# A change to a kernel

A Trainium2 kernel in raw Bass. Each change is traced through the code before it is run; then its result is given, and at the end why.

## The inputs

From the reference program:

~~~python
D_MODEL = 1024
BATCH = 1
SEQ = 512
DEPTH = 1
D_MIX = 2 * D_MODEL
D_CONV = D_MIX // 2
D_LRU = D_MIX - D_CONV
CONV_GROUPS = 8
LRU_HEADS = 8
LRU_HEAD_DIM = D_LRU // LRU_HEADS
CONV_KERNEL = 31
SHORT_CONV = 4
LRU_C = 8.0
D_IN = 3 * D_CONV + 2 * D_LRU
EPS = 1e-6
N_META = 16
GRID_W = 64
Q_BLOCK = 128
ROPE_THETA = 10000.0
MLA_HEADS = 4
Q_LORA = 256
KV_LORA = 128
NOPE_DIM = 128
ROPE_DIM = 64
V_DIM = 128
QK_DIM = NOPE_DIM + ROPE_DIM
GQA_HEADS = 4
GQA_KV_HEADS = 2
GQA_DIM = 128
AXIAL_HALF = GQA_DIM // 2
MLA_WIDTH = MLA_HEADS * V_DIM
GQA_WIDTH = GQA_HEADS * GQA_DIM
MIX_WIDTH = MLA_WIDTH + GQA_WIDTH
IN_SPLITS = (Q_LORA, KV_LORA, ROPE_DIM, GQA_HEADS * GQA_DIM, GQA_KV_HEADS * GQA_DIM, GQA_KV_HEADS * GQA_DIM)
IN_COLS = sum(IN_SPLITS)
IN_OFFSETS = tuple(int(o) for o in np.cumsum(IN_SPLITS)[:-1])
N_EXPERTS = 32
TOP_K = 4
D_FF = D_MODEL
SWIGLU_LIMIT = 7.0
SWIGLU_ALPHA = 1.702
RMS_EPS = 1e-6
LN_EPS = 1e-5
DEEPNORM_ALPHA = (2.0 * DEPTH) ** 0.25
def setup_inputs(seed=0):
    out = dict(first_inputs(seed))
    for name, value in second_inputs(seed + 1).items():
        if name != "x":
            out[name + "_2"] = value
    return out
def setup_inputs(seed=0):
    import zlib
    import numpy as np
    out = dict(_drawn_inputs(seed))
    spreads = {}
    factors = {'dw_b': 4.444,
     'cln_b': 6.888,
     'pw2_b': 3.803,
     'br': 8.0,
     'bi': 4.67,
     'g_q_a_2': 4.67,
     'g_q_gqa_2': 5.606,
     'g_k_gqa_2': 5.089,
     'b_router_2': 3.538,
     'b_gate_up_2': 8.0,
     'b_down_2': 6.41,
     'ln2_b_2': 2.853}
    for name, (base, spread) in spreads.items():
        noise = np.random.default_rng([zlib.crc32(name.encode()), seed]).standard_normal(out[name].shape)
        drawn = base * np.exp(spread * noise) if base else spread * noise
        out[name] = __import__('jax').numpy.asarray(drawn.astype(out[name].dtype))
    for name, factor in factors.items():
        out[name] = (out[name] * factor).astype(out[name].dtype)
    return out
~~~

## The kernel

This version passes the check below. Parts that the changes do not touch are left out, as marked.

~~~python
from contextlib import ExitStack
import math
import concourse.bass as bass
from concourse import mybir
F32 = mybir.dt.float32
F32R = mybir.dt.float32r
I32 = mybir.dt.int32
U32 = mybir.dt.uint32
ALU = mybir.AluOpType
ACT = mybir.ActivationFunctionType
AX = mybir.AxisListType
P = 128
D = 1024
KD = D // P
T = 512
TC = T // P
META = 16
# ... lines 18 to 23 left out
ALPHA = 2.0 ** 0.25
E = 32
TOPK = 4
# ... lines 27 to 30 left out
NONE = 4096.0
ITEMS = 64
BLOCKS = E * 4
# ... lines 34 to 52 left out
TILE = 2048
# ... lines 54 to 68 left out
SLOTS = 6
CHUNKS = 2 * EXPERT_TILES
SPLITS = 4
PAIRS = CHUNKS // 2
LEAD = SPLITS // 2
# ... lines 74 to 77 left out
class Steps:
    def __init__(self, eng, sem):
        self.eng, self.sem, self.n = eng, sem, 0
    def go(self, ins):
        self.n += 1
        ins.then_inc(self.sem, 1)
    def wait(self):
        self.eng.wait_ge(self.sem, self.n)
    def link(self, ins):
        self.go(ins)
        self.wait()
def program(nc, a, out, h1_dram, y_dram):
    slot_rows = nc.dram_tensor("slot_rows", (P * BLOCKS, 2), F32, kind="Internal").ap()
    slot_blocks = slot_rows.rearrange("(p b) w -> p b w", b=BLOCKS)
    with ExitStack() as ctx:
        sems = {}
        def sig(name):
            if name not in sems:
                sems[name] = ctx.enter_context(nc.semaphore(name))
            return sems[name]
        def sb(name, shape, dt=F32):
            return ctx.enter_context(nc.sbuf_tensor(name, shape, dt))
        ps = ctx.enter_context(nc.psum_tensor("ps", [P, 8, 512], F32))
# ... lines 101 to 110 left out
        with nc.sbuf_tensor("arena_head", [P, R_FROM], F32):
            with nc.sbuf_tensor("arena_r", [P, R_TO - R_FROM], F32R) as arena_r:
# ... lines 113 to 122 left out
        def cst(name, lo=0, hi=None, p=P):
            o, n = CONST[name]
            return const[0:p, o + lo:o + (n if hi is None else hi)]
# ... lines 126 to 128 left out
            def take(self, *shape, of=None):
                n = math.prod(shape)
                assert self.at + n <= ARENA, (self.at, n)
                v = arena[:, self.at:self.at + n] if of is None else of[:, self.at - R_FROM:self.at - R_FROM + n]
                self.at += n
                if len(shape) == 2:
                    v = v.rearrange("p (a b) -> p a b", b=shape[1])
                if len(shape) == 3:
                    v = v.rearrange("p (a b c) -> p a b c", b=shape[1], c=shape[2])
                return v
# ... lines 139 to 212 left out
        h1 = h
        h1T = Area(KD * T).take(2, KD, P)
        m3 = Area(0)
        xe = m3.take(D)
        ysb = m3.take(D)
        actv = m3.take(D)
        glu = m3.take(2, T)
        gsig = m3.take(2, T)
        oh = m3.take(TC, P)
        posm = m3.take(TC, E)
        assert m3.at <= AT_H - KD * E
        ext = Area(after_h).take(SLOTS - RING1, TILE)
        m3 = Area(after_h + (SLOTS - RING1) * TILE)
        ln_rows = m3.take(2, D)
        bdown_raw = m3.take(D)
        bdown = m3.take(D, of=arena_r)
        gT = m3.take(T, of=arena_r)
        mk = m3.take(TC * TOPK, E)
        mkt = m3.take(TC * TOPK, E)
        routed = m3.take(TC, E)
        gm4 = m3.take(TC, P)
        gmat = gm4[:, :, 0:E]
        logit = m3.take(TC, E)
        flags = m3.take(E, 3)
        fsum = m3.take(96)
        feq = m3.take(96)
        ftmp = m3.take(96)
        evb = m3.take(2, P)
        elist = m3.take(ITEMS)
# ... lines 242 to 252 stand in the diff
        used = [0]
        def col(name, n=None):
            if name not in cols:
                cols[name] = (used[0], n)
                used[0] += n
                assert used[0] <= 512
            o, n = cols[name]
# ... lines 260 to 262 left out
        x2_ss, unused = col("x2_ss", TC), col("unused", 1)
# ... lines 264 to 268 left out
        o_ss, o_ln, o_rstd = (col(n, 2 * TC) for n in ("o_ss", "o_ln", "o_rstd"))
        ln_ln, ln_rstd = (col(n, TC) for n in ("ln_ln", "ln_rstd"))
        nv0, gsum = col("nv0", TC), col("gsum", TC)
        ev, tv = col("ev", 1), col("tv", 1)
        spare, ln_shift = col("spare", 1), col("ln_shift", TC)
# ... lines 274 to 279 stand in the diff
        row_at = sb("row_at", [P, TC * TOPK], I32)
        bint = sb("bint", [1, ITEMS], I32)
        eint = sb("eint", [1, ITEMS], I32)
        nint = sb("nint", [1, 1], I32)
        def rows_of(t):
            return P if t < TC else META
        BANK_QN = [4 + j for j in range(HM)]
        ONE = cst("one")
        IDENT = cst("ident")
# ... lines 289 to 324 left out
        BIAS_BANK = (4, 5, 6, 2)
        loads_before = [len([n for n in range(N_PHASE1) if n % RING1 == s_]) if s_ < RING1 else 0 for s_ in range(SLOTS)]
        def both_rows(tt, e):
            ident = cst("ident")
            return tt(eo[:], ident[:, bass.ds(e, 1)].to_broadcast([P, P]), ident[:, bass.ds(e + E, 1)].to_broadcast([P, P]),
                      ALU.add).then_inc(sig("eo_ready"), 1)
# ... lines 331 to 372 left out
        def wait_alone(eng, sem, value):
            eng.wait_ge(sig("list_ready"), 1)
            eng.wait_ge(sem, value)
            eng.wait_ge(sig("list_ready"), 2)
        block = ctx.enter_context(nc.Block())
        @block.sync
        def _(sp):
            sp.dma_start(chan[:], a["chan"]).then_inc(sig("chan_in"), 16)
            for k in range(KD):
                sp.dma_start(hT[:, k, :], a["xT"][k * P:(k + 1) * P, :]).then_inc(sig("xT_in"), 16)
            sp.dma_start(const[:], a["const"]).then_inc(sig("const_in"), 16)
            def load(n, dst, src):
                if n >= RING1:
                    sp.wait_ge(*last_use(n - RING1))
                sp.dma_start(dst, src).then_inc(tile_ready[n % RING1], 16)
# ... lines 388 to 402 left out
            for n in range(N_IN2):
                g, kk = n // 2, n % 2
                lo, w = ((0, 448), (448, 512), (960, 512))[g]
                load(T_IN2 + n, tile(T_IN2 + n)[:, 0:4 * w].rearrange("p (k n) -> p k n", k=4),
                     a["w_in_2"][kk * 512:(kk + 1) * 512, lo:lo + w].rearrange("(k p) n -> p k n", p=P))
# ... lines 408 to 413 left out
            def expert_tile(j, e):
                x = ring[:, j % SLOTS, :] if j % SLOTS < RING1 else ext[:, j % SLOTS - RING1, :]
                if j < 8:
                    half, g = j // 4, j % 4
                    src = a["w_gate_up_2"][bass.ds(e, 1), g * 256:(g + 1) * 256, half * D:(half + 1) * D]
                else:
                    src = a["w_down_2"][bass.ds(e, 1), (j - 8) * 256:(j - 7) * 256, :]
                sp.dma_start(x.rearrange("p (k n) -> p k n", k=2), src.rearrange("o (k p) n -> p (o k) n", p=P)).then_inc(tile_ready[j % SLOTS], 16)
            for j in range(EXPERT_TILES):
                if j < RING1:
                    sp.wait_ge(*last_use(max(n for n in range(N_PHASE1) if n % RING1 == j)))
                elif j == RING1:
                    sp.wait_ge(sig("o_used"), TC + 2)
# ... lines 427 to 433 stand in the diff
                for j in range(EXPERT_TILES):
# ... lines 435 to 441 stand in the diff
                sp.wait_ge(sig("out_ready"), t + 1)
                sp.dma_start(out[t * P:(t + 1) * P, :], ybuf[t]).then_inc(sig("out_written"), 16)
            for q in range(2):
                sp.wait_ge(sig("out_ready"), TC + q)
                sp.dma_start(out[T - P:T, q * 512:(q + 1) * 512], ybuf[TC - 1][:, q * 512:(q + 1) * 512]).then_inc(sig("out_written"), 16)
            sp.wait_ge(sig("out_written"), 16 * (TC + 1))
        @block.gpsimd
        def _(pool):
            nc.gpsimd.memset(v[:, :, 0:TAPS - 1], 0.0).then_inc(sig("pads_zero"), 1)
            nc.gpsimd.memset(lxb[:, :, 0:STAPS - 1], 0.0).then_inc(sig("pads_zero"), 1)
            pst = Steps(pool, sig("pool_step"))
            G = nc.gpsimd
            pool.wait_ge(sig("c_act"), 3)
            z_, zz, se = lam_z, rate, nrate
            pst.link(G.tensor_tensor(zz, z_, z_, ALU.mult))
            pst.link(G.memset(se, 1.0 / 21))
            for q in range(19, 0, -2):
                pst.link(G.tensor_tensor(se, se, zz, ALU.mult))
                pst.link(G.tensor_scalar(se, se, 1.0 / q, None, ALU.add))
# ... lines 461 to 464 left out
            G.tensor_scalar(se, zz, -1.0, None, ALU.mult).then_inc(sig("rate"), 1)
            pool.wait_ge(sig("const_in"), 16)
            pool.wait_ge(sig("c_act"), 1)
            for k in range(KD):
                G.tensor_scalar(crep[:, k, :], cst("ones"), c_act[:, k:k + 1], None, ALU.mult).then_inc(sig("crep"), 1)
# ... lines 470 to 472 left out
            pool.wait_ge(sig("slots_made"), 2)
            pool.dma_start(slot_blocks, fill).then_inc(sig("slots_stored"), 16)
            pool.dma_start(slot_s, fill[:, 0, :]).then_inc(sig("slot_s_in"), 16)
            for j in range(KD):
                for q in range(1, FIRST_TAPS[j]):
# ... lines 478 to 481 left out
                    G.tensor_tensor(vc[:, j, :], vc[:, j, :], tap_out[:, at % 4, :], ALU.add).then_inc(sig("tap_added"), 1)
            pool.wait_ge(sig("slots_stored"), 16)
            pool.wait_ge(sig("u_taken"), N_IN)
            pool.dma_start(gate1[:], a["rows"][:, ROWS["gate_b"]:ROWS["gate_b"] + D].partition_broadcast(P)).then_inc(sig("gateb_in"), 16)
            pool.dma_start(x2[:], a["x"].rearrange("(t p) d -> p t d", p=P)).then_inc(sig("xtok_in"), 16)
            pool.wait_ge(sig("pw2_ready"), 2 * N_PW2)
            pool.dma_start(rows1.rearrange("p a b -> p (a b)"),
                           a["rows"][:, ROWS["final_g"]:ROWS["final_g"] + 3 * D].partition_broadcast(P)).then_inc(sig("rows1_in"), 16)
            pool.dma_start(h[0:META, TC, :], a["meta_tokens_2"][:, :]).then_inc(sig("meta_in"), 16)
            def load_rows(dst, name, n, signal):
                pool.dma_start(dst, a["rows"][:, ROWS[name]:ROWS[name] + n].partition_broadcast(P)).then_inc(signal, 16)
# ... lines 493 to 508 left out
            nc.gpsimd.memset(gm4[:, :, 3 * E:], 0.0).then_inc(sig("pads_zero"), 1)
            pool.wait_ge(sig("pads_zero"), 5)
            nc.gpsimd.memset(xe, 0.0).then_inc(sig("pads_zero"), 1)
            for t in range(TC):
                pool.wait_ge(sig("h1_ready"), t + 1)
                pool.dma_start(h1_dram[t * P:(t + 1) * P, :], h1[:, t, :]).then_inc(sig("h1_stored"), 16)
            load_rows(ln_rows[:, 0, :], "ln2_g", D, sig("ln_rows_in"))
            load_rows(ln_rows[:, 1, :], "ln2_b", D, sig("ln_rows_in"))
            pool.wait_ge(sig("pads_zero"), 6)
            pool.wait_ge(sig("h1_stored"), 16 * TC)
# ... lines 519 to 563 stand in the diff
        @block.tensor
        def _(pe):
            mm = nc.tensor.matmul
            def lru_gates(pe, j):
                b = 4 + 2 * (j % 2)
                pe.wait_ge(sig("xs"), j + 1)
# ... lines 570 to 575 left out
            def channel_mean(pe):
                pe.wait_ge(sig("gates_taken"), 16)
                for k in range(KD):
                    pe.wait_ge(sig("conv"), k + 1)
                    i = nc.tensor.matmul(ps[:, 4, :], cst("mean"), vc[:, k, :], start=(k == 0), stop=(k == KD - 1))
# ... lines 581 to 586 left out
            def attention(pe):
                mm = nc.tensor.matmul
                def scores(u):
# ... lines 590 to 594 left out
                    for lo, hi, bb in ((0, T, b), (T, L, b + 1)):
                        dst = ps[:, bb, 0:hi - lo]
# ... lines 597 to 611 left out
                def weigh(u):
# ... lines 613 to 616 left out
                    for c in range(LC):
# ... lines 618 to 622 left out
                        i = mm(ps[:, 6 + u % 2, 0:P], pT[0:r, u % 2, c * P:(c + 1) * P], val, start=(c == 0), stop=(c == LC - 1))
# ... lines 624 to 632 left out
                    if u + 2 < len(UNITS):
                        scores(u + 2)
                    weigh(u)
            def turn_o(t):
                pe.wait_ge(sig("o_norm"), 2 * (t + 1))
# ... lines 638 to 686 stand in the diff
                        w = split[:, w_, c % SPLITS, :]
                        for q in range(2):
                            m = mm(ps[:, banks + q, :], lhs[:, x_, k, :], w[:, q * 512:(q + 1) * 512], start=start, stop=stop)
                        return m
                    def pair(p, banks, lhs, k, start, stop):
                        for n_ in range(2):
                            c = 2 * p + n_
                            pe.wait_ge(sig("hi_ready"), i * CHUNKS + (c + 1))
                            product(c, banks, lhs, k + n_, 0, 0, start and n_ == 0, False)
                            product(c, banks, lhs, k + n_, 1, 0, False, False).then_inc(sig("hi_used"), 1)
                        pe.wait_ge(sig("lo_ready"), i * PAIRS + (LEAD + p + 1))
                        product(2 * p, banks, lhs, k, 0, 1, False, False)
                        product(2 * p + 1, banks, lhs, k + 1, 0, 1, False, stop).then_inc(sig("lo_used"), 1)
# ... lines 700 to 705 stand in the diff
                                    pe.wait_ge(sig("eo_ready"), i + 1)
                                for q in range(2):
                                    mm(ps[:, 2 * half + q, :], eo[:], bgu[:, half * D + q * 512:half * D + (q + 1) * 512], start=False, stop=False)
                            if half == 1 and p == 2:
                                pe.wait_ge(sig("act_ready"), i * 2 + 1)
                                turn(actv[:, 0:512], 6).then_inc(sig("at_ps"), 1)
                            pair(4 * half + p, 2 * half, xTs, 2 * p, p == 0, p == 3)
                    pe.wait_ge(sig("y_ready"), i + 1)
                    for p in range(4):
                        if p == 0:
                            pe.wait_ge(sig("at_lo"), i * 2 + 3)
                        if p == 1:
                            pe.wait_ge(sig("act_ready"), i * 2 + 2)
                            turn(actv[:, 512:1024], 6).then_inc(sig("at_ps"), 1)
                            pe.wait_ge(sig("gathered"), i * 16 + 32)
                            turn(xe[:, 0:512], 7).then_inc(sig("xt_ps"), 1)
                            turn(xe[:, 512:1024], 1).then_inc(sig("xt_ps"), 1)
                        if p == 2:
                            pe.wait_ge(sig("at_lo"), i * 2 + 4)
                        pair(8 + p, 4, aTs, 2 * p, p == 0, p == 3)
            pe.wait_ge(sig("const_in"), 16)
            for kk in range(KD):
                pe.wait_ge(sig("xsq"), kk + 1)
                mm(ps[:, 4, :], cst("mean"), rep[:, kk % 2, :], start=(kk == 0), stop=(kk == KD - 1)).then_inc(sig("xsq_summed"), 1)
# ... lines 730 to 749 left out
            for n in range(N_IN):
                if n >= 2:
                    pe.wait_ge(sig("u_taken"), n - 1)
                dst = [ps[:, 2 * (n % 2) + half, :] for half in range(2)]
# ... lines 754 to 824 left out
            def turn_h(i):
# ... lines 826 to 834 left out
                for k in range(KD):
                    dst = ps[:, b, k * META:(k + 1) * META] if t == TC else ps[:, b + k // 4, (k % 4) * P:(k % 4 + 1) * P]
                    m = nc.tensor.transpose(dst, h[0:r, t, k * P:(k + 1) * P], cst("ident", 0, r, r))
# ... lines 838 to 869 left out
                    i = nc.tensor.transpose(ps[:, 0, j * P:j * P + r], src, cst("ident", 0, r, r))
# ... lines 871 to 877 left out
                    i = nc.tensor.transpose(ps[:, bank, j * P:j * P + r], src[0:r, j * P:(j + 1) * P], cst("ident", 0, r, r))
# ... lines 879 to 926 left out
            def values(t):
# ... lines 928 to 932 left out
                bank = BANK_QN[t] if t < TC else 2
# ... lines 934 to 1010 left out
        def _(act):
# ... lines 1012 to 1266 left out
            def mix_high(i):
# ... lines 1268 to 1273 left out
                dst = split[:, 0, 2 * (n % 2):2 * (n % 2) + 2, :].rearrange("p a b -> p (a b)")
# ... lines 1275 to 1291 left out
            def h1_out(t):
                act.wait_ge(sig("h1T_ps"), t + 1)
                for q in range(2):
                    A(h1T[:, t % 2, 4 * q:4 * q + 4, :], ps[:, OUT_BANK[t] + q, :].rearrange("p (k n) -> p k n", k=4), ACT.Copy).then_inc(sig("h1T"), 1)
# ... lines 1296 to 1317 left out
                mix_high(i)
            h1_rstd(0)
            h1_rstd(1)
            h1_out(0)
            h1_rstd(2)
# ... lines 1323 to 1342 stand in the diff
                act.wait_ge(sig("slot_s_in"), n * 16 + 16)
                A(ysb, ps[:, 4:6, :].rearrange("p a b -> p (a b)"), ACT.Copy, scale=gate_s[:]).then_inc(sig("y_ready"), 1)
            with act.Fori(0, n_items) as i:
                def split_high(lo, hi):
                    for c in range(lo, hi):
                        if c % 2 == 0:
                            j = c // 2
                            act.wait_ge(tile_ready[j % SLOTS], i * 32 + 16 * (loads_before[j % SLOTS] + j // SLOTS + 1))
                        act.wait_ge(sig("hi_used"), i * CHUNKS + (c + 1))
                        if c % 2 == 0:
                            act.wait_ge(sig("lo_ready"), i * PAIRS + (c // 2 + 1))
                        A(split[:, 0, c % SPLITS, :], chunk(c), ACT.Copy).then_inc(sig("hi_ready"), 1)
                def sigmoid(half):
                    act.wait_ge(sig("lo_used"), i * PAIRS + (4 * (half + 1) + SPLITS // 2))
                    gu = ps[:, 2 * half:2 * half + 2, :].rearrange("p b (n o) -> p (b n) o", o=2)
                    A(glu[:, half, :], gu[:, :, 0], ACT.Relu, scale=-1.0, bias=top).then_inc(sig("glu_ready"), 1)
                    act.wait_ge(sig("glu_ready"), i * 2 + (half + 1))
                    A(gsig[:, half, :], glu[:, half, :], ACT.Sigmoid, scale=-SWALPHA, bias=sig_top).then_inc(sig("gsig_ready"), 1)
# ... lines 1361 to 1372 left out
                for q in range(2):
                    act.wait_ge(sig("xt_ps"), i * 2 + 3 + q)
# ... lines 1375 to 1386 left out
        def _(dve):
            V = nc.vector
            st = Steps(dve, sig("dve_step"))
# ... lines 1390 to 1418 left out
            def one_tap(j, bank):
# ... lines 1420 to 1423 left out
                acc = ps[:, 4 + j % 4, :] if in_bank[j] else vc[:, j, :]
                in_bank[j] = bank and (q < TAPS - 1 or j in MERGED)
                dst = ps[:, 4 + j % 4, :] if in_bank[j] else vc[:, j, :]
# ... lines 1427 to 1451 left out
            def weights_low(s):
# ... lines 1453 to 1455 left out
                hi, lo = split_parts(s)
                V.tensor_tensor(lo[:, c_], tile(ring_tile(s))[:, c_], hi[:, c_], ALU.subtract).then_inc(sig("w_lo"), 1)
            def lru_vec(j):
                r, ig, s, al = (lru[:, q, :] for q in range(4))
                dve.wait_ge(sig("logs"), j + 1)
                V.tensor_tensor(r, r, s, ALU.subtract).then_inc(sig("logd"), 1)
# ... lines 1462 to 1471 left out
            for k in range(KD):
                dve.wait_ge(sig("hT_hi"), k + 1)
                V.tensor_tensor(hT_low[k], hT[:, k, :], hT_hi[k], ALU.subtract).then_inc(sig("hT_low"), 1)
            weights_low(-N_INR)
            weights_low(-N_INR + 1)
            V.tensor_scalar(fill_i[:, :, 0], cst("tok", TC - 1, TC).to_broadcast([P, BLOCKS]), float(P), None,
                            ALU.add).then_inc(sig("slots_made"), 1)
# ... lines 1479 to 1669 left out
            def rotate_heads(unit):
# ... lines 1671 to 1683 left out
                cc = tab[0:r, t, 64:128].rearrange("p (o a n) -> p o a n", o=1, a=2).to_broadcast([r, n_, 2, 32])
# ... lines 1685 to 1744 left out
            def mix_low(i):
# ... lines 1746 to 1751 left out
                V.scalar_tensor_tensor(split[:, 1, s_, :].rearrange("p a b -> p (a b)")[:, c_], tile(T_O + n)[:, c_], ch("g_o", 4 * (n // 2) + kk),
                                       split[:, 0, s_, :].rearrange("p a b -> p (a b)")[:, c_], ALU.mult, ALU.subtract).then_inc(sig("w_lo"), 1)
# ... lines 1754 to 1759 left out
            def oT_low(t):
                for q in range(2):
                    dve.wait_ge(sig("oT"), 2 * t + q + 1)
                    V.tensor_tensor(oT[t][:, 1, 4 * q:4 * q + 4, :], ps[:, TURN_BANK[t] + q, :].rearrange("p (k n) -> p k n", k=4),
                                    oT[t][:, 0, 4 * q:4 * q + 4, :], ALU.subtract).then_inc(sig("oT_lo"), 1)
# ... lines 1765 to 1782 left out
            V.tensor_tensor(bgu[E:2 * E, :], bgu_raw[E:2 * E, :], bgu[E:2 * E, :], ALU.subtract).then_inc(sig("bgu_lo"), 1)
            V.tensor_tensor(bdown[2 * E:3 * E, :], bdown_raw[2 * E:3 * E, :], bdown[2 * E:3 * E, :], ALU.subtract).then_inc(sig("bgu_lo"), 1)
            for i in range(12, 16):
                mix_low(i)
            def h1_norm(t):
                dve.wait_ge(sig("o_used"), t + 3)
                for half in range(2):
                    c_ = slice(half * 512, (half + 1) * 512)
                    st.go(V.scalar_tensor_tensor(h1[:, t, c_], h[:, t, c_], ALPHA, ps[:, OUT_BANK[t] + half, :], ALU.mult, ALU.add))
                st.wait()
                for q in range(2):
                    st.go(V.bn_stats(bn_part[:, t, 6 * q:6 * q + 6], h1[:, t, q * 512:(q + 1) * 512]))
                st.wait()
                V.bn_aggr(bn_mv[:, t, :], bn_part[:, t, :]).then_inc(sig("ln1_var"), 1)
                if t == 0:
                    dve.wait_ge(sig("ln_rows_in"), 32)
                dve.wait_ge(sig("ln1_var"), t + 1)
                st.link(V.scalar_tensor_tensor(h1[:, t, :], h1[:, t, :], bn_mv[:, t, 0:1], ln_rows[:, 0, :], ALU.subtract, ALU.mult))
                dve.wait_ge(sig("ln1_rstd"), t + 1)
                V.scalar_tensor_tensor(h1[:, t, :], h1[:, t, :], ln_rstd[:, t:t + 1], ln_rows[:, 1, :], ALU.mult, ALU.add).then_inc(sig("h1_ready"), 1)
            def spread(x, n):
                return x.rearrange("p (m o) -> p m o", o=1).to_broadcast([P, x.shape[1], n])
            def over_k(x, n):
                return x.rearrange("p (t k) e -> p t e k", t=n)
            def choose(t):
                k_ = slice(TOPK * t, TOPK * (t + 1))
                dve.wait_ge(sig("logits_ps"), t + 1)
                st.link(V.tensor_tensor(logit[:, t, :], ps[:, OUT_BANK[t], 0:E], qk_rows[:, 2 * P:2 * P + E], ALU.add))
                st.link(V.max(v8[:, t, :], logit[:, t, :]))
                V.tensor_scalar(nv0[:, t:t + 1], v8[:, t, 0:1], -1.0, None, ALU.mult).then_inc(sig("best"), 1)
                st.link(V.max_index(i8[:, t, :], v8[:, t, :], logit[:, t, :]))
                st.link(V.tensor_copy(if4[:, k_], i8[:, t, 0:TOPK]))
# ... lines 1815 to 1854 stand in the diff
            st.link(V.tensor_tensor(ftmp, feq, cst("over_t"), ALU.mult))
            st.link(V.tensor_reduce(tv, ftmp, AX.X, ALU.add))
# ... lines 1857 to 1906 stand in the diff
                    s_ = slice(2 * p % SPLITS, 2 * p % SPLITS + 2)
                    dve.wait_ge(sig("hi_ready"), i * CHUNKS + (2 * p + 2))
                    dve.wait_ge(sig("lo_used"), i * PAIRS + (p + 1))
                    V.tensor_tensor(split[:, 1, s_, :].rearrange("p a b -> p (a b)"), chunk_pair(p),
                                    split[:, 0, s_, :].rearrange("p a b -> p (a b)"), ALU.subtract).then_inc(sig("lo_ready"), 1)
# ... lines 1912 to 1915 left out
                def gate_part(half):
                    gu = ps[:, 2 * half:2 * half + 2, :].rearrange("p b (n o) -> p (b n) o", o=2)
                    dve.wait_ge(sig("gsig_ready"), i * 2 + (half + 1))
                    V.scalar_tensor_tensor(gsig[:, half, :], gu[:, :, 0], LIMIT, gsig[:, half, :], ALU.min, ALU.mult).then_inc(sig("lin_ready"), 1)
                def activation(half):
                    a_ = actv[:, half * 512:(half + 1) * 512]
                    dve.wait_ge(sig("lin_ready"), i * 2 + (half + 3))
                    V.scalar_tensor_tensor(a_, a_, 1.0, gsig[:, half, :], ALU.add, ALU.mult).then_inc(sig("act_ready"), 1)
# ... lines 1924 to 1947 left out
            def last_stats(t):
# ... lines 1949 to 1951 left out
                st.wait()
# ... lines 1953 to 2007 left out
def kernel(**inputs):
# ... lines 2009 to 2039 left out
    h1_dram = nc.dram_tensor("h1_rows", (T, D), F32, kind="Internal").ap()
# ... lines 2041 to 2045 left out
~~~

## The check

Each version is built for the chip and then run in the instruction-level simulator with its race detector on. The run must end, and the outputs must be finite and agree with the reference within bounds. A version can fail by a data race, a semaphore race, a deadlock, NaN or inf, wrong values, a read of memory that it has not written, or a refusal by the build. The simulator fills memory that was never written with NaN and refuses most reads of bytes that still belong to an earlier tile. The race detector takes semaphore waits and drains, with what follows from them, as order. Queue order serves between TensorE's matmuls and transposes, except in the row-tile case below; on another engine it does not order a compute instruction's write after an earlier compute instruction's read, whatever the distance. It also counts as data races, when nothing orders them, two engines on one PSUM bank and 32-partition quadrant, reads included; two matmuls from different row tiles of one tiling mode into one bank and quadrant; and two Pool instructions in which different Q7 cores both read or both write the same 16 partitions, the cores being counted from each operand's start partition. A wait on an engine's compute instruction covers its earlier compute instructions. Most reads of SBUF or PSUM bytes last written under another tensor's name are refused, padding included.

## Change 1, to the kernel above

~~~diff
--- before.py
+++ after.py
@@ -242,11 +242,12 @@
         tlist = m3.take(ITEMS)
         v8 = m3.take(TC, 8)
         if4 = m3.take(TC * TOPK)
-        place, over = m3.take(TC * TOPK), m3.take(TC * TOPK)
+        place, over, over_x = m3.take(TC * TOPK), m3.take(TC * TOPK), m3.take(TC * TOPK)
         blist = m3.take(ITEMS)
         gates = m3.take(TC, TOPK)
-        cur = m3.take(TC)
-        dcur = m3.take(TC, 2)
+        dcur = m3.take(TC)
+        cum3 = m3.take(E)
+        oh1 = gsig[:, 0, :].rearrange("p (t n) -> p t n", t=TC)
         ybuf = [ext[:, q // 2, (q % 2) * D:(q % 2 + 1) * D] for q in range(TC)]
         bgu_raw = m3.take(2 * D)
         cols = {}
@@ -274,6 +275,7 @@
         top, sig_top, mark = col("top", 1), col("sig_top", 1), col("mark", 2)
         i8 = sb("i8", [P, TC, 8], U32)
         slot_g, slot_s = slots[:, 0:2], slots[:, 2:4]
+        idx_first = sb("idx_first", [P, 2], I32)
         idx_g, idx_s, gate_s = slots[:, 0:1].bitcast(I32), slots[:, 2:3].bitcast(I32), slots[:, 3:4]
         pair_rows = slots[:, 4:36].rearrange("p (j w) -> p j w", w=2)
         pair_rows_i = slots[:, 4:36].bitcast(I32).rearrange("p (j w) -> p j w", w=2)
@@ -427,7 +429,7 @@
                 elif j >= SLOTS:
                     sp.wait_ge(sig("lo_ready"), LEAD + (j - SLOTS + 1))
                 expert_tile(j, 0)
-            sp.wait_ge(sig("list_ready"), 3)
+            sp.wait_ge(sig("list_ready"), 4)
             n_items = sp.value_load(nint[0:1, 0:1], min_val=E, max_val=E + 16)
             with sp.Fori(1, n_items) as i:
                 e = sp.value_load(eint[0:1, bass.ds(i, 1)], min_val=0, max_val=E - 1)
@@ -435,7 +437,7 @@
                     before = (i - 1) if j < SLOTS else i
                     wait_alone(sp, sig("lo_ready"), sp.to_reg(before * PAIRS + (LEAD + (j - SLOTS) % EXPERT_TILES + 1)))
                     expert_tile(j, e)
-            wait_alone(sp, sig("scattered"), n_items * 16 + 16)
+            wait_alone(sp, sig("scattered"), n_items * 16)
             for t in range(TC):
                 sp.dma_start(ybuf[t], y_dram[t * P:(t + 1) * P, :]).then_inc(sig(f"y{t}_in"), 16)
             for t in range(TC - 1):
@@ -519,45 +521,69 @@
             last_token = pool.to_reg(T - 1)
             last_row = pool.to_reg(T + P - 1)
             last_slot = pool.to_reg(P * BLOCKS - 1)
-            def gather():
-                nc.gpsimd.indirect_dma_start(out=xe, out_offset=None, in_=h1_dram, in_offset=bass.IndirectOffsetOnAxis(idx_g, 0),
+            def gather(rows):
+                nc.gpsimd.indirect_dma_start(out=xe, out_offset=None, in_=h1_dram, in_offset=bass.IndirectOffsetOnAxis(rows, 0),
                                              bounds_check=last_token, oob_is_err=False).then_inc(sig("gathered"), 16)
+            def store_pairs(lo, hi):
+                for j in range(lo, hi):
+                    nc.gpsimd.indirect_dma_start(out=slot_rows, out_offset=bass.IndirectOffsetOnAxis(row_at[:, j:j + 1], 0), in_=pair_rows[:, j, :],
+                                                 in_offset=None, bounds_check=last_slot, oob_is_err=True).then_inc(sig("slots_stored"), 16)
             pool.wait_ge(sig("idx0_ready"), 1)
-            gather()
+            gather(idx_first[:, 0:1])
+            pool.wait_ge(sig("oh_ready"), 1)
+            by_k = lambda x: x.rearrange("p (t k) e -> p t k e", t=TC)
+            pst.link(G.tensor_tensor(by_k(mkt), by_k(mk), posm.rearrange("p t (o e) -> p t o e", o=1).to_broadcast([P, TC, TOPK, E]), ALU.mult))
+            for n in (16, 8, 4, 2):
+                pst.link(G.tensor_tensor(mkt[:, :, 0:n], mkt[:, :, 0:n], mkt[:, :, n:2 * n], ALU.add))
+            pst.link(G.tensor_tensor(place, mkt[:, :, 0], mkt[:, :, 1], ALU.add))
+            pst.link(G.tensor_scalar(over, place, float(P), None, ALU.is_ge))
+            for x in (2 * P, 3 * P):
+                pst.link(G.tensor_scalar(over_x, place, float(x), None, ALU.is_ge))
+                pst.link(G.tensor_tensor(over, over, over_x, ALU.add))
+            pst.link(G.tensor_scalar(place, place, float(BLOCKS), None, ALU.mult))
+            pst.link(G.tensor_scalar(over, over, float(1 - P * BLOCKS), None, ALU.mult))
+            pst.link(G.tensor_tensor(place, place, over, ALU.add))
+            pst.link(G.tensor_scalar(over, if4, 4.0, None, ALU.mult))
+            pst.link(G.tensor_tensor(place, place, over, ALU.add))
+            pst.link(G.tensor_copy(row_at[:], place))
+            pool.wait_ge(sig("slots_made"), 3)
+            store_pairs(0, 2)
+            pool.wait_ge(sig("idx0_ready"), 2)
+            pool.wait_ge(sig("xt_ps"), 2)
+            gather(idx_first[:, 1:2])
+            store_pairs(2, TC * TOPK)
             for c in range(TC):
                 pool.wait_ge(sig("acc"), 2 * (c + 1))
                 pool.dma_start(y_dram[c * P:(c + 1) * P, :], h1[:, c, :]).then_inc(sig("y_begun"), 16)
                 if c == 0:
                     pool.dma_start(y_dram[T:T + P, :], h1[:, 0, :]).then_inc(sig("y_begun"), 16)
-            pool.wait_ge(sig("slots_made"), 4)
-            for j in range(TC * TOPK):
-                nc.gpsimd.indirect_dma_start(out=slot_rows, out_offset=bass.IndirectOffsetOnAxis(row_at[:, j:j + 1], 0), in_=pair_rows[:, j, :],
-                                             in_offset=None, bounds_check=last_slot, oob_is_err=True).then_inc(sig("slots_stored"), 16)
             pool.wait_ge(sig("list_ready"), 4)
             n_items = pool.value_load(nint[0:1, 0:1], min_val=E, max_val=E + 16)
             def scatter():
                 nc.gpsimd.indirect_dma_start(out=y_dram, out_offset=bass.IndirectOffsetOnAxis(idx_s, 0), in_=ysb, in_offset=None,
                                              bounds_check=last_row, oob_is_err=True, compute_op=ALU.add).then_inc(sig("scattered"), 16)
             outputs = pool.to_reg(n_items + 1)
+            pool.wait_ge(sig("slots_stored"), 16 * (TC * TOPK + 1))
+            pool.wait_ge(sig("y_ready"), 1)
+            pool.dma_start(slot_s.rearrange("p (o w) -> p o w", o=1), slot_blocks[:, 0:1, :]).then_inc(sig("slot_s_in"), 16)
             pool.wait_ge(sig("y_begun"), 16 * (TC + 1))
-            pool.wait_ge(sig("slots_stored"), 16 * (TC * TOPK + 1))
-            with pool.Fori(1, n_items + 1) as m:
+            with pool.Fori(1, n_items) as m:
                 i = m - 1
                 def load_slots(dst, item, signal):
                     b = pool.value_load(bint[0:1, bass.ds(item, 1)], min_val=0, max_val=BLOCKS - 1)
                     pool.dma_start(dst.rearrange("p (o w) -> p o w", o=1), slot_blocks[:, bass.ds(b, 1), :]).then_inc(signal, 16)
-                wait_alone(pool, sig("gathered"), pool.to_reg(m * 16))
-                load_slots(slot_g, m, sig("slot_g_in"))
-                wait_alone(pool, sig("y_ready"), m)
-                scatter()
-                wait_alone(pool, sig("xt_ps"), pool.to_reg(m * 2))
-                wait_alone(pool, sig("slot_g_in"), pool.to_reg(m * 16))
-                gather()
-                wait_alone(pool, sig("scattered"), pool.to_reg(m * 16))
-                load_slots(slot_s, i, sig("slot_s_in"))
+                wait_alone(pool, sig("gathered"), pool.to_reg(m * 16 + 16))
+                load_slots(slot_g, m + 1, sig("slot_g_in"))
                 wait_alone(pool, sig("hi_used"), pool.to_reg(i * CHUNKS + (SPLITS + 11)))
                 e = pool.value_load(eint[0:1, bass.ds(m, 1)], min_val=0, max_val=E - 1)
                 both_rows(nc.gpsimd.tensor_tensor, e)
+                wait_alone(pool, sig("xt_ps"), pool.to_reg(m * 2 + 2))
+                wait_alone(pool, sig("slot_g_in"), pool.to_reg(m * 16))
+                gather(idx_g)
+                wait_alone(pool, sig("y_ready"), pool.to_reg(m + 1))
+                scatter()
+                wait_alone(pool, sig("scattered"), pool.to_reg(m * 16))
+                load_slots(slot_s, m, sig("slot_s_in"))
             wait_alone(pool, sig("y_ready"), outputs)
             scatter()
             wait_alone(pool, sig("gathered"), n_items * 16 + 16)
@@ -638,49 +664,58 @@
                 for k in range(KD):
                     i = nc.tensor.transpose(ps[:, TURN_BANK[t] + k // 4, (k % 4) * P:(k % 4 + 1) * P], o_tok[:, t, k * P:(k + 1) * P], IDENT)
                 i.then_inc(sig("oT_ps"), 1)
-            def item_index():
+            def item_index(one, bank):
                 for c in range(TC):
-                    i = mm(ps[:, 4, 0:2], oh[:, c, :], dcur[:, c, :], start=(c == 0), stop=(c == TC - 1))
+                    i = mm(ps[:, bank, 0:1], one[:, c, :], dcur[:, c:c + 1], start=(c == 0), stop=(c == TC - 1))
                 i.then_inc(sig("idx_ps"), 1)
             def turn(x, bank):
                 for k in range(4):
                     i = nc.tensor.transpose(ps[:, bank, k * P:(k + 1) * P], x[:, k * P:(k + 1) * P], IDENT)
                 return i
             def experts(pe):
-                for c in range(TC):
-                    pe.wait_ge(sig("masks"), c + 1)
-                    for cc in range(c + 1):
-                        mm(ps[:, 3, c * E:(c + 1) * E], cst("before") if cc == c else cst("ones"), routed[:, cc, :],
-                           start=(cc == 0), stop=(cc == c))
-                for c in range(TC):
-                    i = mm(ps[:, 3, TC * E:(TC + 1) * E], cst("ones"), routed[:, c, :], start=(c == 0), stop=(c == TC - 1))
-                i.then_inc(sig("lists_ps"), 1)
-                pe.wait_ge(sig("oh_ready"), 1)
-                item_index()
-                pe.wait_ge(sig("over_ready"), 2)
-                for q in range(2):
-                    i = mm(ps[:, 3, q * E:(q + 1) * E], evb[0:E, q, :], cst("ident", 0, E, E), start=True, stop=True)
-                i.then_inc(sig("lists_ps"), 1)
+                def running(lo, hi, lhs, cols, start, stop):
+                    return mm(ps[:, 3, lo * E:hi * E], cst(lhs), cols, start=start, stop=stop)
+                every = routed.rearrange("p t e -> p (t e)")
+                pe.wait_ge(sig("masks"), TC)
+                running(0, 3, "before", every[:, 0:3 * E], True, False)
+                running(1, 3, "ones", every[:, 0:2 * E], False, False)
+                running(2, 3, "ones", every[:, 0:E], False, True)
+                running(3, 4, "ones", cum3, True, False)
+                pe.wait_ge(sig("masks"), TC + 1)
+                running(3, 4, "before", routed[:, 3, :], False, True).then_inc(sig("lists_ps"), 1)
+                running(4, 5, "ones", cum3, True, False)
+                running(4, 5, "ones", routed[:, 3, :], False, True).then_inc(sig("lists_ps"), 1)
                 pe.wait_ge(sig("masks"), TC + 2)
                 for c in range(TC):
                     i = nc.tensor.transpose(ps[:, 5, c * P:(c + 1) * P], gm4[:, c, :], IDENT)
-                i.then_inc(sig("lists_ps"), 1)
-                pe.wait_ge(sig("gT"), 2)
-                pe.wait_ge(sig("bgu_lo"), 2)
-                pe.wait_ge(sig("idx0_ready"), 1)
-                for c in range(TC):
+                    if c < 2:
+                        i.then_inc(sig(("hi_used", "lo_used")[c]), (SPLITS, SPLITS // 2)[c])
+                i.then_inc(sig("turned_gates"), 1)
+                pe.wait_ge(sig("oh_ready"), 1)
+                item_index(oh, 7)
+                pe.wait_ge(sig("oh_ready"), 2)
+                item_index(oh1, 1)
+                def shares(c):
                     if c >= 2:
                         pe.wait_ge(sig("acc"), 2 * (c - 1))
                     for q in range(2):
                         mm(ps[:, BIAS_BANK[2 * (c % 2) + q], :], gT[:, c * P:(c + 1) * P], bdown[:, q * 512:(q + 1) * 512],
                            start=True, stop=True).then_inc(sig("bdown_ps"), 1)
+                pe.wait_ge(sig("gT"), 2)
+                pe.wait_ge(sig("bgu_lo"), 2)
+                shares(0)
+                shares(1)
+                pe.wait_ge(sig("over_ready"), 2)
+                for q in range(2):
+                    i = mm(ps[:, 3, q * E:(q + 1) * E], evb[0:E, q, :], cst("ident", 0, E, E), start=True, stop=True)
+                i.then_inc(sig("lists_ps"), 1)
+                pe.wait_ge(sig("idx0_ready"), 2)
                 pe.wait_ge(sig("gathered"), 16)
-                nc.tensor.transpose(ps[:, 7, 0:P], xe[:, 0:P], IDENT).then_inc(sig("hi_used"), SPLITS)
-                nc.tensor.transpose(ps[:, 7, 0:P], xe[:, 0:P], IDENT).then_inc(sig("lo_used"), SPLITS // 2)
                 turn(xe[:, 0:512], 7).then_inc(sig("xt_ps"), 1)
                 turn(xe[:, 512:1024], 1).then_inc(sig("xt_ps"), 1)
-                pe.wait_ge(sig("acc"), 2 * TC)
-                pe.wait_ge(sig("list_ready"), 3)
+                shares(2)
+                shares(3)
+                pe.wait_ge(sig("list_ready"), 1)
                 n_items = pe.value_load(nint[0:1, 0:1], min_val=E, max_val=E + 16)
                 with pe.Fori(0, n_items) as i:
                     def product(c, banks, lhs, k, x_, w_, start, stop):
@@ -700,6 +735,8 @@
                     pe.wait_ge(sig("xt_lo"), i * 2 + 2)
                     for half in range(2):
                         pe.wait_ge(sig("lin_ready"), i * 2 + (half + 1))
+                        if half == 1:
+                            pe.wait_ge(sig("acc"), 2 * TC)
                         for p in range(4):
                             if p == 1:
                                 if half == 0:
@@ -1323,20 +1360,23 @@
             h1_out(1)
             h1_rstd(3)
             h1_out(2)
-            h1_out(3)
-            for t in range(TC):
+            def gate_exp(t):
                 act.wait_ge(sig("best"), t + 1)
                 A(gates[:, t, :], v8[:, t, 0:TOPK], ACT.Exp, bias=nv0[:, t:t + 1], accum_out=gsum[:, t:t + 1]).then_inc(sig("gate_exp"), 1)
-            act.wait_ge(sig("lists_ps"), 3)
+            for t in range(TC - 1):
+                gate_exp(t)
+            h1_out(3)
+            gate_exp(TC - 1)
+            act.wait_ge(sig("gate_exp"), TC)
+            A(unused, ONE, ACT.Sigmoid)
+            act.wait_ge(sig("turned_gates"), 1)
             A(gT, ps[:, 5, :], ACT.Copy).then_inc(sig("gT"), 1)
             def high(x, q, bank, signal):
                 A(x[:, 0, 4 * q:4 * q + 4, :], ps[:, bank, :].rearrange("p (k n) -> p k n", k=4), ACT.Copy).then_inc(signal, 1)
             for q in range(2):
                 act.wait_ge(sig("xt_ps"), q + 1)
                 high(xTs, q, 7 - 6 * q, sig("xt_hi"))
-            act.wait_ge(sig("list_ready"), 3)
-            act.wait_ge(sig("gate_exp"), TC)
-            A(unused, ONE, ACT.Sigmoid)
+            act.wait_ge(sig("list_ready"), 1)
             n_items = act.value_load(nint[0:1, 0:1], min_val=E, max_val=E + 16)
             def output(n):
                 act.wait_ge(sig("lo_used"), n * PAIRS + SPLITS // 2)
@@ -1815,40 +1855,62 @@
                 st.link(V.tensor_tensor(mk[:, k_, :], cst("iota", 0, E).rearrange("p (o e) -> p o e", o=1).to_broadcast([P, TOPK, E]),
                                         spread(if4[:, k_], E), ALU.is_equal))
                 V.tensor_reduce(routed[:, t:t + 1, :], over_k(mk[:, k_, :], 1), AX.X, ALU.add).then_inc(sig("masks"), 1)
-            for t in range(TC):
-                h1_norm(t)
-            for t in range(TC):
-                choose(t)
-            dve.wait_ge(sig("gate_exp"), TC)
-            st.link(V.reciprocal(gsum, gsum))
-            st.link(V.tensor_tensor(gates, gates, spread(gsum, TOPK), ALU.mult))
-            st.link(V.tensor_tensor(mkt, mk, spread(gates.rearrange("p t k -> p (t k)"), E), ALU.mult))
-            V.tensor_reduce(gmat, over_k(mkt, TC), AX.X, ALU.add).then_inc(sig("masks"), 1)
-            dve.wait_ge(sig("lists_ps"), 1)
-            dve.wait_ge(sig("masks"), TC + 1)
-            st.go(V.tensor_scalar(dcur[:, :, 0], cst("tok"), -NONE, None, ALU.add))
-            st.link(V.scalar_tensor_tensor(posm.rearrange("p t e -> p (t e)"), ps[:, 3, 0:TC * E], 1.0, routed.rearrange("p t e -> p (t e)"), ALU.add, ALU.mult))
-            st.link(V.tensor_scalar(posm, posm, -1.0, None, ALU.add))
-            def slots_of(m, s):
-                s.go(V.tensor_copy(cur.rearrange("p (t o) -> p t o", o=1), posm[:, :, m:m + 1]))
-                s.link(V.tensor_copy(dcur[:, :, 1:2], gm4[:, :, m:m + 1]))
-            def one_hot():
-                V.tensor_tensor(oh, cst("iota").rearrange("p (o e) -> p o e", o=1).to_broadcast([P, TC, P]), spread(cur, P),
-                                ALU.is_equal).then_inc(sig("oh_ready"), 1)
+            def gates_of(lo, hi):
+                n, k_ = hi - lo, slice(TOPK * lo, TOPK * hi)
+                dve.wait_ge(sig("gate_exp"), hi)
+                st.link(V.reciprocal(gsum[:, lo:hi], gsum[:, lo:hi]))
+                st.link(V.tensor_tensor(gates[:, lo:hi, :], gates[:, lo:hi, :], spread(gsum[:, lo:hi], TOPK), ALU.mult))
+                st.link(V.tensor_tensor(mkt[:, k_, :], mk[:, k_, :], spread(gates[:, lo:hi, :].rearrange("p t k -> p (t k)"), E), ALU.mult))
+                st.link(V.tensor_reduce(gmat[:, lo:hi, :], over_k(mkt[:, k_, :], n), AX.X, ALU.add))
+                return V.tensor_copy(gm4[:, lo:hi, E:3 * E].rearrange("p t (o e) -> p t o e", o=2),
+                                     gmat[:, lo:hi, :].rearrange("p t (o e) -> p t o e", o=1).to_broadcast([P, n, 2, E]))
+            def one_hot(dst, expert):
+                V.tensor_tensor(dst, cst("iota").rearrange("p (o e) -> p o e", o=1).to_broadcast([P, TC, P]),
+                                posm[:, :, expert:expert + 1].to_broadcast([P, TC, P]), ALU.is_equal).then_inc(sig("oh_ready"), 1)
             def low(x, q, bank, signal):
                 V.tensor_tensor(x[:, 1, 4 * q:4 * q + 4, :], ps[:, bank, :].rearrange("p (k n) -> p k n", k=4),
                                 x[:, 0, 4 * q:4 * q + 4, :], ALU.subtract).then_inc(signal, 1)
-            slots_of(0, st)
-            one_hot()
+            for t in range(TC):
+                h1_norm(t)
+            for t in range(TC - 1):
+                choose(t)
+            dve.wait_ge(sig("masks"), TC - 1)
+            st.link(V.tensor_tensor(cum3, routed[:, 0, :], routed[:, 1, :], ALU.add))
+            V.tensor_tensor(cum3, cum3, routed[:, 2, :], ALU.add).then_inc(sig("masks"), 1)
+            st.go(gates_of(0, TC - 1))
+            st.go(V.tensor_scalar(dcur, cst("tok"), -NONE, None, ALU.add))
+            st.go(V.tensor_copy(pair_rows_i[:, :, 0].rearrange("p (t k) -> p t k", t=TC), spread(cst("tok"), TOPK)))
             st.go(V.memset(top, LIMIT))
             st.go(V.memset(sig_top, SWALPHA * LIMIT))
+            st.go(V.tensor_copy(elist[:, 0:E], cst("iota", 0, E)))
+            st.go(V.memset(tlist[:, 0:E], 0.0))
+            V.memset(glu[:, 0, 0:1], 0.0).then_inc(sig("lin_ready"), 2)
+            V.memset(glu[:, 1, 0:1], 0.0).then_inc(sig("at_lo"), 2)
+            both_rows(V.tensor_tensor, 0)
+            V.memset(mark[:, 1:2], 0.0).then_inc(sig("lo_ready"), LEAD)
+            st.wait()
+            choose(TC - 1)
+            gates_of(TC - 1, TC).then_inc(sig("masks"), 1)
+            dve.wait_ge(sig("lists_ps"), 1)
+            dve.wait_ge(sig("masks"), TC + 2)
+            st.link(V.scalar_tensor_tensor(posm.rearrange("p t e -> p (t e)"), ps[:, 3, 0:TC * E], 1.0, routed.rearrange("p t e -> p (t e)"), ALU.add, ALU.mult))
+            st.link(V.tensor_scalar(posm, posm, -1.0, None, ALU.add))
+            one_hot(oh, 0)
+            one_hot(oh1, 1)
+            dve.wait_ge(sig("lists_ps"), 2)
             for t in range(3):
                 st.go(V.tensor_scalar(flags[:, :, t], ps[:, 3, TC * E:(TC + 1) * E], float(P * (t + 1)), None, ALU.is_gt))
+            dve.wait_ge(sig("idx_ps"), 1)
+            V.tensor_scalar(idx_first[:, 0:1], ps[:, 7, 0:1], NONE, None, ALU.add).then_inc(sig("idx0_ready"), 1)
             st.wait()
-            dve.wait_ge(sig("idx_ps"), 1)
-            V.tensor_scalar(idx_g, ps[:, 4, 0:1], NONE, None, ALU.add).then_inc(sig("idx0_ready"), 1)
             fl = flags.rearrange("p e t -> p (e t)")
             st.link(V.tensor_tensor_scan(fsum, cst("ones", 0, 96), fl, 0.0, ALU.mult, ALU.add))
+            V.tensor_scalar(nint[0:1, :], fsum[0:1, 95:96], float(E), None, ALU.add).then_inc(sig("list_ready"), 1)
+            V.tensor_copy(pair_rows[:, :, 1], gates.rearrange("p t k -> p (t k)")).then_inc(sig("slots_made"), 1)
+            dve.wait_ge(sig("gT"), 1)
+            V.tensor_tensor(gT[E:2 * E, :], ps[E:2 * E, 5, :], gT[E:2 * E, :], ALU.subtract).then_inc(sig("gT"), 1)
+            dve.wait_ge(sig("idx_ps"), 2)
+            V.tensor_scalar(idx_first[:, 1:2], ps[:, 1, 0:1], NONE, None, ALU.add).then_inc(sig("idx0_ready"), 1)
             st.link(V.scalar_tensor_tensor(feq, fsum, cst("part1"), fl, ALU.is_equal, ALU.mult))
             st.link(V.tensor_tensor(ftmp, feq, cst("over_e"), ALU.mult))
             st.link(V.tensor_reduce(ev, ftmp, AX.X, ALU.add))
@@ -1857,50 +1919,31 @@
             st.link(V.tensor_scalar(tv, tv, NONE, None, ALU.add))
             for q, x in enumerate((ev, tv)):
                 V.tensor_scalar(evb[:, q, :], cst("ones"), x, None, ALU.mult).then_inc(sig("over_ready"), 1)
-            V.tensor_copy(gm4[:, :, E:3 * E].rearrange("p t (o e) -> p t o e", o=2),
-                          gmat.rearrange("p t (o e) -> p t o e", o=1).to_broadcast([P, TC, 2, E])).then_inc(sig("masks"), 1)
-            st.go(V.tensor_copy(elist[:, 0:E], cst("iota", 0, E)))
-            st.go(V.memset(tlist[:, 0:E], 0.0))
-            dve.wait_ge(sig("lists_ps"), 2)
+            def begin_rows(lo, hi):
+                for n in range(lo, hi):
+                    c, q = n // 2, n % 2
+                    dve.wait_ge(sig("bdown_ps"), n + 1)
+                    x = h1[:, c, q * 512:(q + 1) * 512]
+                    V.scalar_tensor_tensor(x, x, ALPHA, ps[:, BIAS_BANK[2 * (c % 2) + q], :], ALU.mult, ALU.add).then_inc(sig("acc"), 1)
+            dve.wait_ge(sig("h1_stored"), 16 * TC)
+            begin_rows(0, 4)
+            dve.wait_ge(sig("lists_ps"), 3)
+            dve.wait_ge(sig("list_ready"), 1)
             st.go(V.tensor_copy(elist[:, E:2 * E], ps[:, 3, 0:E]))
             V.tensor_copy(tlist[:, E:2 * E], ps[:, 3, E:2 * E]).then_inc(sig("list_ready"), 1)
             st.wait()
             V.tensor_copy(eint[0:1, :], elist[0:1, :]).then_inc(sig("list_ready"), 1)
-            V.tensor_scalar(nint[0:1, :], fsum[0:1, 95:96], float(E), None, ALU.add).then_inc(sig("list_ready"), 1)
-            dve.wait_ge(sig("list_ready"), 1)
+            dve.wait_ge(sig("list_ready"), 2)
             st.link(V.tensor_scalar(blist, tlist, 1.0 / P, None, ALU.mult))
             st.link(V.scalar_tensor_tensor(blist, elist, 4.0, blist, ALU.mult, ALU.add))
             V.tensor_copy(bint[0:1, :], blist[0:1, :]).then_inc(sig("list_ready"), 1)
-            by_k = lambda x: x.rearrange("p (t k) e -> p t k e", t=TC)
-            st.link(V.tensor_tensor(by_k(mkt), by_k(mk), posm.rearrange("p t (o e) -> p t o e", o=1).to_broadcast([P, TC, TOPK, E]), ALU.mult))
-            st.link(V.tensor_reduce(place, mkt, AX.X, ALU.add))
-            st.link(V.tensor_scalar(over, place, float(P), None, ALU.is_ge))
-            for x in (2 * P, 3 * P):
-                st.link(V.scalar_tensor_tensor(over, place, float(x), over, ALU.is_ge, ALU.add))
-            st.link(V.scalar_tensor_tensor(place, if4, 4.0 / BLOCKS, place, ALU.mult, ALU.add))
-            st.link(V.tensor_scalar(place, place, float(BLOCKS), None, ALU.mult))
-            V.scalar_tensor_tensor(row_at[:], over, float(1 - P * BLOCKS), place, ALU.mult, ALU.add).then_inc(sig("slots_made"), 1)
-            st.go(V.tensor_copy(pair_rows_i[:, :, 0].rearrange("p (t k) -> p t k", t=TC), spread(cst("tok"), TOPK)))
-            st.wait()
-            V.tensor_copy(pair_rows[:, :, 1], gates.rearrange("p t k -> p (t k)")).then_inc(sig("slots_made"), 1)
-            dve.wait_ge(sig("gT"), 1)
-            V.tensor_tensor(gT[E:2 * E, :], ps[E:2 * E, 5, :], gT[E:2 * E, :], ALU.subtract).then_inc(sig("gT"), 1)
-            dve.wait_ge(sig("h1_stored"), 16 * TC)
-            for c in range(TC):
-                for q in range(2):
-                    dve.wait_ge(sig("bdown_ps"), 2 * c + q + 1)
-                    x = h1[:, c, q * 512:(q + 1) * 512]
-                    V.scalar_tensor_tensor(x, x, ALPHA, ps[:, BIAS_BANK[2 * (c % 2) + q], :], ALU.mult, ALU.add).then_inc(sig("acc"), 1)
-            dve.wait_ge(sig("list_ready"), 3)
-            V.memset(glu[:, 0, 0:1], 0.0).then_inc(sig("lin_ready"), 2)
-            V.memset(glu[:, 1, 0:1], 0.0).then_inc(sig("at_lo"), 2)
-            both_rows(V.tensor_tensor, 0)
-            V.memset(mark[:, 1:2], 0.0).then_inc(sig("lo_ready"), LEAD)
             for q in range(2):
                 dve.wait_ge(sig("xt_hi"), q + 1)
                 low(xTs, q, 7 - 6 * q, sig("xt_lo"))
+            begin_rows(4, 2 * TC)
             dve.wait_ge(sig("lin_ready"), 2)
             dve.wait_ge(sig("at_lo"), 2)
+            dve.wait_ge(sig("list_ready"), 1)
             n_items = dve.value_load(nint[0:1, 0:1], min_val=E, max_val=E + 16)
             with dve.Fori(0, n_items) as i:
                 def split_low(p):
~~~

### Trace

1. The diff, hunk by hunk.
 - Buffers: `over_x`, `cum3` and a flat `dcur` are taken from `m3`, `cur` goes, and `oh1` becomes a view of `gsig[:, 0, :]`. `idx_first` is a new [P, 2] I32 tensor.
 - sync: `list_ready` is awaited at 4 instead of 3, and the final `scattered` count becomes `n_items * 16`.
 - gpsimd: the `row_at` arithmetic moves here from Vector, the first two gathers use `idx_first`, slot stores are split 0..2 and 2..16, and the item loop has one fewer trip.
 - tensor: the counts in bank 3 are regrouped, `lists_ps` is incremented at new points, `turned_gates` is new, item indices go to banks 7 and 1, and `shares` is interleaved with the rest.
 - PE loop: the wait on `acc` at `2 * TC` moves inside.
 - scalar: gate exponentials come earlier, and `list_ready` is awaited at 1.
 - vector: `choose(3)` is deferred, `nint` comes first, and `begin_rows` is split 0..4 and 4..8.

2. Who writes the new buffers? `cum3` is written by two Vector adds, the first linked by `st`, the second incrementing `masks`. `dcur` is written by a `tensor_scalar`, covered by `st.wait()`. `over_x` is written on Pool before it is added. `idx_first` columns 0 and 1 are written before `idx0_ready` reaches 1 and 2. `oh1` lies in `gsig`, which ScalarE rewrites only in the loop, after `lo_used` from PE instructions that follow `item_index(oh1, 1)`. Each name has its writer first.

3. Does `masks` count as PE expects? `choose(0..2)` give 1, 2, 3; `cum3` gives 4; `choose(3)` gives 5; `gates_of(3, 4)` gives 6. PE waits 4 for `every[:, 0:3E]` and `cum3`, 5 for `routed[:, 3, :]`, and 6 for `gm4`. The three values match their data, all from one engine.

4. Are the counts right under the accumulate flags? The trip is `running(0, 3, "before", ..., True, False)`, then columns E..3E add `ones` times routed 0 and 1, then 2E..3E add routed 0. Chunk 2 thus holds before·r2 + ones·r1 + ones·r0, as the old double loop did. `running(3, 4, "ones", cum3, True, False)` clears bits over bank 3, but columns 0..3E are finished by then, and the Trainium skill's PSUM page says that only bits, not data, are cleared. Columns 3E..4E get cum3 and before·r3; 4E..5E then start afresh. The values are right.

5. When may Vector read bank 3? The old code put one `lists_ps` increment after every count matmul, the totals in `TC * E:(TC + 1) * E` included. The new code has `running(3, 4, "before", routed[:, 3, :], False, True).then_inc(sig("lists_ps"), 1)`, followed by `running(4, 5, "ones", cum3, True, False)` and `running(4, 5, "ones", routed[:, 3, :], False, True).then_inc(sig("lists_ps"), 1)`. With E = 32 the first increment arrives with columns 96..128 complete. Two matmuls into columns 128..160 of the same bank 3 follow it.
 Vector does `dve.wait_ge(sig("lists_ps"), 1)` and `dve.wait_ge(sig("masks"), TC + 2)`, then reads `ps[:, 3, 0:TC * E]`, columns 0..128 of bank 3, all 128 partitions. Could anything hold it behind the second pair? `lists_ps` at 1 covers that PE instruction and earlier ones, not the later two. `masks` at 6 is Vector's own increment and comes from no PE instruction after those matmuls. The wait on `lists_ps` at 2 stands only before the `flags` writes, after `posm` and both `one_hot` calls.
 Could the read be held to finish before PE writes? PE issues the second pair with no wait between, so no. Disjoint columns do not help: the PSUM page states that a PE write and a VectorE read on one bank and quadrant collide whatever the columns, and the check counts this. The two accesses, PE writes to bank 3 columns 128..160 and the Vector read of columns 0..128, are unordered on all four quadrants.

6. Other banks. `gm4` transposes go to bank 5; ScalarE copies after `turned_gates`, Vector subtracts after `gT` at 1, and `shares(0)` writes banks 4 and 5 after `gT` at 2: ordered. `item_index(oh, 7)` writes bank 7, read after `idx_ps` 1, while PE writes bank 1. The turns into 7 and 1 follow `idx0_ready` at 2, past both reads. `evb` matmuls rewrite bank 3 after `over_ready` at 2, and Vector's `flags` reads of it completed by the `st.wait()` before the scan.

7. Does `shares(2)` stall? It waits `acc` at 2, `shares(3)` at 4. `begin_rows(0, 4)` raises `acc` to 4 from `bdown_ps` 1..4, given by shares 0 and 1. `begin_rows(4, 8)` stands after `xt_hi`, which needs `xt_ps`, which PE gives before `shares(2)`. The in-loop `acc` wait at 8 is fed by Vector before its loop. No cycle appears.

8. `list_ready` now reads nint 1, tlist 2, eint 3, bint 4. PE, ScalarE and Vector need only nint and await 1; sync and Pool await 4. Vector awaits 2 before `blist`. All increments come from Vector in order.

9. The Pool loop, with n_items = 32 at least: m = 1..31. First trip: `gathered` at 32 comes from the two initial gathers, `slot_g` is loaded for item 2, the third gather follows `xt_ps` at 4, and the scatter follows `y_ready` 2. Middle trip m = 16 loads item 17. Last trip m = 31 loads item 32, inside the 64 entries of `bint`; elist has zeros or NONE entries there, whose fill rests on the unchanged sentinel arithmetic. In all 31 scatters in the loop plus one after make 32, matching sync's `n_items * 16`. `gathered` totals 2 + 31 = 33, matching `n_items * 16 + 16`.

10. Pool arithmetic: `place`, `over` and `row_at` are in SBUF, legal for GpSimd, each linked by `pst`. Halving 32 columns by 16, 8, 4, 2 and a last add sums all of them. The formula is place·128 + 4·expert + over·(1 − 16384), as before. `mkt` was last read on Vector before `oh_ready`, which Pool awaits.

11. Weighing: buffers, counts and loops close. Step 5 does not: the early `lists_ps` increment releases a Vector read of bank 3 while two PE writes to bank 3 are still to come, on any schedule without an ordering edge. The forecast is that the race detector reports a PSUM bank conflict.

Verdict before the run: it fails with a data race (chance of passing: 8 in 100).

### Result

The version failed with a data race.

~~~text
PsumBankConflict: PSUM bank conflict (core 0): DVE READ(ps) and the earlier PE WRITE(ps) both use PSUM bank 3, partitions 0-31, and nothing orders them: the earlier instruction is PE instruction #2616 and engine DVE is only synchronized with PE instructions through #2614.
Prior Instruction I-3931 :  PE Matmult out=[dt.float32@ps_set+1664:[[4096, 128], [1, 32]]] in=[dt.float32@arena_set+24192:[[29760, 128], [1, 32]], dt.float32@const_set+128:[[858, 128], [1, 128]]] start_tensor_calc=False stop_tensor_calc=True tile_size=(128, 128) tile_position=(0, 0)  update:S[lists_ps]++1
Current Instruction I-7560 : DVE TensorScalarPtr wait:S[masks]>=6 out=[dt.float32@arena_set+5632:[[29760, 128], [1, 128]]] in=[dt.float32@ps_set+1536:[[4096, 128], [1, 128]], 1, dt.float32@arena_set+24096:[[29760, 128], [1, 128]]] op0=AluOpType.add reverse0=False op1=AluOpType.mult reverse1=False apply_transpose=False is_tensor_scalar_addr=False is_scalar_tensor_tensor=True is_tensor_tensor_scan=False negate_second_output=False  update:S[dve_step]++1
~~~

## Trying a fix

Step 5 found it. In the message, PE #2616 is the second `running(4, 5, ...)`, at `ps_set+1664`, bank 3 column 128; DVE I-7560 is the `posm` read from `ps_set+1536`, ordered only through #2614. A repair can put both total matmuls before that read.

~~~diff
--- before.py
+++ after.py
@@ -1892,5 +1892,5 @@
             choose(TC - 1)
             gates_of(TC - 1, TC).then_inc(sig("masks"), 1)
-            dve.wait_ge(sig("lists_ps"), 1)
+            dve.wait_ge(sig("lists_ps"), 2)
             dve.wait_ge(sig("masks"), TC + 2)
             st.link(V.scalar_tensor_tensor(posm.rearrange("p t e -> p (t e)"), ps[:, 3, 0:TC * E], 1.0, routed.rearrange("p t e -> p (t e)"), ALU.add, ALU.mult))
~~~

At 2, `lists_ps` covers #2616 and every earlier PE write to bank 3. The next writes there wait for `over_ready` at 2, after the Vector reads. No cycle arises: both total matmuls need only `masks` at `TC + 1`, which Vector gives earlier. No count or buffer changes, and the later wait at 2 becomes redundant. The remaining risk is a second fault in the reordered Pool loop or in a left-out line; the printed counts there close. Chance of passing: 83 in 100.

The patched version failed with a data race.

~~~text
PsumBankConflict: PSUM bank conflict (core 0): Activation READ(ps) and the earlier PE WRITE(ps) both use PSUM bank 4, partitions 0-31, and nothing orders them: the earlier instruction is PE instruction #2643 and engine Activation is only synchronized with PE instructions through #2642. Two engines may not access one 2048-byte PSUM bank within the same 32-partition quadrant at the same time, reads included and whether or not their bytes overlap (here partitions 0-127 on PE and 0-127 on Activation): the bank is one single-ported RAM per partition and the hardware does not arbitrate. On trn2 the NEFF runs to completion and NRT reports TRAINIUM_NC_ERROR_TYPE_PSUM_COLLISION (NRT_EXEC_COMPLETED_WITH_ERR, code 1004), a colliding read can return corrupted data and a colliding Activation or DVE write is mostly dropped; measured for every pairing of a PE write, an Activation read or write and a DVE read or write in one block, clean across quadrants and across banks. Order the two with a semaphore wait, or put them on different banks. (neuron-cc's scheduler fences such pairs, in a pass concours
~~~

### A second try, on top of the first

The bank 3 fault is gone; another that it hid now shows. Counted on from #2616, #2643 is the first matmul of `shares(2)`, into `BIAS_BANK[0]`, bank 4; #2642 ends the turns that `xt_ps` reports. The message is cut before the Activation instruction, likely `output(0)`, which reads `ps[:, 4:6, :]`. Its `lo_used` count of 2 now comes from the gate transposes, before `shares(2)`. The old `lo_ready` increment of `LEAD`, which the first `split_high` awaits, followed all `acc` work; the change moved it ahead. A repair can put that read after `shares(2)` and after Vector's reads of banks 4 and 5: `acc` at 6, `2 * (TC - 1)`, covers both. Waiting in `output` keeps the early splits; moving `lo_ready` back would delay them.

~~~diff
--- before.py
+++ after.py
@@ -1380,4 +1380,5 @@
             n_items = act.value_load(nint[0:1, 0:1], min_val=E, max_val=E + 16)
             def output(n):
+                act.wait_ge(sig("acc"), 2 * (TC - 1))
                 act.wait_ge(sig("lo_used"), n * PAIRS + SPLITS // 2)
                 act.wait_ge(sig("slot_s_in"), n * 16 + 16)
~~~

Vector's sixth `acc` increment follows its reads of banks 4 and 5 and its wait on `bdown_ps` at 6, so both `shares(2)` matmuls are covered. The next PE writes there wait for `y_ready`. No cycle arises: `acc` at 6 needs `xt_hi`, given before ScalarE's loop, and earlier PE work. Increments 7 and 8 follow the counted ones on Vector, so they are safe. The risk is a left-out access that also leaned on the old late `lo_ready`. Chance of passing: 82 in 100.

The patched version passed the check.

The pass confirms the causes: with the first hunk alone the bank 3 message went, and with the second the bank 4 message too. It does not prove that the cut message means `output(0)`: the calls of `output` are left out, and the same wait also orders any later read on ScalarE. The patch cures the faults, not run on a chip. It gives up the overlap of the `posm` read with the total matmuls. Putting the first `lists_ps` increment on the last total matmul, which would then add 2, should also serve; that was not run.

## Why change 1 failed

The deciding rule, from the check and the Trainium skill's PSUM page, is that two engines whose accesses nothing orders can collide on a bank and quadrant even at disjoint columns. Before the change, the counts had one `lists_ps` increment, after the totals too, so Vector could not read while PE still wrote there.

The second fault falls under the same rule. An initial credit that lets a loop begin early, such as the increments of `lo_used` and `lo_ready` before it, orders only the work issued ahead of it. In the original, the first `lo_used` credit came from PE after all bias matmuls, and the `LEAD` increment of `lo_ready` stood after all of Vector's `acc` work. The first held the first `output` behind the matmuls; the second held it behind Vector's reads too, provided that a `split_high` call comes before it in the left-out lines. The credits became early; the read in `output` needed an order of its own.

A run on a chip can go wrong if the accesses coincide: the PSUM page reports `PSUM_COLLISION` with status 1004 and wrong data for the reader. Not run on a chip.

The trace in hindsight. The forecast was right, and step 5 decided it.

Steps 6 and 11 are too broad, as the second run showed: they call the other banks ordered and say that the rest closes, without weighing ScalarE's `output`, which reads banks 4 and 5. Its printed waits, `lo_used` and `slot_s_in`, did not hold the first such read behind `shares(2)`. Nor do they by themselves hold it behind Vector's reads of those banks in `begin_rows(4, 2 * TC)`. The first fault hid this one, because the run stopped at bank 3.

Step 9's words on `elist` entries beyond the items are a guess: `over_e` and `over_t` are left out, and the printed `NONE` is added to `tv`, which feeds `tlist`. The failing run did not test the Pool loop counts of step 9; the patched version ran the same Pool loop to the end and passed.

To carry over. When one completion increment is split in two, or a loop's first credit is moved ahead, so that a reader may start earlier, check whether any other engine's remaining accesses, reads included, still use the bank and quadrants that the reader touches with no order between them, since disjoint columns of one PSUM bank and quadrant do not keep two engines apart.
